# Binding of the per-sequence DMA semaphores to their Python names in the gated pool and dilated attention encoder

A Trainium2 kernel in raw Bass, reviewed for correctness before it was run.

## The reference

~~~python
import math
import jax, jax.numpy as jnp
from jax import lax
import numpy as np
D_MODEL = 1024
BATCH = 1
SEQ = 1024
DEPTH = 1
DEC_BATCH = 1
DEC_SEQ = 1024
PAST_LEN = 128
HEAD_DIM = 64
HEADS_PER_GROUP = 4
ATTN_PATTERNS = ((128, 1), (512, 4), (2048, 16))
N_ATTN_HEADS = HEADS_PER_GROUP * len(ATTN_PATTERNS)
ATTN_WIDTH = N_ATTN_HEADS * HEAD_DIM
ATTN_OUT_WIDTH = HEADS_PER_GROUP * HEAD_DIM
ROPE_DIM = HEAD_DIM // 4
ROPE_THETA = 500000.0
POOL_WINDOWS = (2, 4, 8, 16)
POOL_WIDTH = D_MODEL // 2
POOL_GROUP = POOL_WIDTH // len(POOL_WINDOWS)
IN_WIDTH = POOL_WIDTH + 3 * ATTN_WIDTH
D_FF = -(-8 * D_MODEL // (3 * 256)) * 256
BLOCK_Q = 64
NORM_EPS = 1e-6
kernel_name = "gated_pool_dilated_attn_encoder"
def rmsnorm(x, g):
    xf = x.astype(jnp.float32)
    y = xf * lax.rsqrt(jnp.mean(xf * xf, axis=-1, keepdims=True) + NORM_EPS) * g.astype(jnp.float32)
    return y.astype(x.dtype)
def partial_rope(t, pos):
    half = ROPE_DIM // 2
    inv = jnp.asarray(ROPE_THETA ** (-np.arange(half, dtype=np.float32) / half), dtype=jnp.float32)
    ang = pos[:, None] * inv[None, :]
    cos = jnp.cos(ang)[None, :, None, :]
    sin = jnp.sin(ang)[None, :, None, :]
    tf = t.astype(jnp.float32)
    x1 = tf[..., :half]
    x2 = tf[..., half:ROPE_DIM]
    rot = jnp.concatenate([x1 * cos - x2 * sin, x2 * cos + x1 * sin, tf[..., ROPE_DIM:]], axis=-1)
    return rot.astype(t.dtype)
def pool_mixer(u, maps, scale):
    B, S, _ = u.shape
    uf = u.astype(jnp.float32)
    c = jnp.pad(jnp.cumsum(uf, axis=1), ((0, 0), (1, 0), (0, 0)))
    pos = np.arange(S)
    outs = []
    for g, w in enumerate(POOL_WINDOWS):
        sl = slice(g * POOL_GROUP, (g + 1) * POOL_GROUP)
        lo = np.clip(pos - w // 2, 0, S)
        hi = np.clip(pos + w // 2, 0, S)
        cnt = jnp.asarray((hi - lo).astype(np.float32))[None, :, None]
        cg = c[..., sl]
        outs.append((cg[:, hi] - cg[:, lo]) / cnt - uf[..., sl])
    pooled = jnp.stack(outs, axis=2)
    mixed = jnp.einsum('bsgc,gcd->bsgd', pooled, maps.astype(jnp.float32)).reshape(B, S, POOL_WIDTH)
    return (mixed * scale.astype(jnp.float32)).astype(u.dtype)
def dilated_window_attention(q, k, v, window, dilation):
    B, S, H, E = q.shape
    d = dilation
    n = S // d
    R = (window // 2) // d
    qb = math.gcd(n, BLOCK_Q)
    nb = n // qb
    span = qb + 2 * R
    def to_sub(t):
        return t.reshape(B, n, d, H, E).transpose(0, 2, 1, 3, 4)
    qs = to_sub(q).reshape(B, d, nb, qb, H, E)
    pad = ((0, 0), (0, 0), (R, R), (0, 0), (0, 0))
    kp = jnp.pad(to_sub(k), pad)
    vp = jnp.pad(to_sub(v), pad)
    kidx = np.arange(nb)[:, None] * qb + np.arange(span)[None, :]
    kb = kp[:, :, kidx]
    vb = vp[:, :, kidx]
    s = jnp.einsum('bdnqhe,bdnkhe->bdnhqk', qs, kb, preferred_element_type=jnp.float32) * (E ** -0.5)
    rel = np.arange(span)[None, :] - R - np.arange(qb)[:, None]
    key_sub = kidx - R
    mask = (np.abs(rel) <= R)[None] & ((key_sub >= 0) & (key_sub < n))[:, None, :]
    s = jnp.where(jnp.asarray(mask)[None, None, :, None], s, -jnp.inf)
    m = jnp.max(s, axis=-1, keepdims=True)
    p = jnp.exp(s - m)
    den = jnp.sum(p, axis=-1, keepdims=True)
    o = jnp.einsum('bdnhqk,bdnkhe->bdnqhe', p, vb.astype(jnp.float32)) / den.transpose(0, 1, 2, 4, 3, 5)
    lse = (m + jnp.log(den))[..., 0].transpose(0, 1, 2, 4, 3)
    o = o.reshape(B, d, n, H, E).transpose(0, 2, 1, 3, 4).reshape(B, S, H, E)
    lse = lse.reshape(B, d, n, H).transpose(0, 2, 1, 3).reshape(B, S, H)
    return o, lse
def attention_branch(z_attn):
    B, S, _ = z_attn.shape
    q = z_attn[..., :ATTN_WIDTH].reshape(B, S, N_ATTN_HEADS, HEAD_DIM)
    k = z_attn[..., ATTN_WIDTH:2 * ATTN_WIDTH].reshape(B, S, N_ATTN_HEADS, HEAD_DIM)
    v = z_attn[..., 2 * ATTN_WIDTH:].reshape(B, S, N_ATTN_HEADS, HEAD_DIM)
    pos = jnp.arange(S, dtype=jnp.float32)
    q = partial_rope(q, pos)
    k = partial_rope(k, pos)
    outs, lses = [], []
    for g, (w, dil) in enumerate(ATTN_PATTERNS):
        hs = slice(g * HEADS_PER_GROUP, (g + 1) * HEADS_PER_GROUP)
        o, l = dilated_window_attention(q[:, :, hs], k[:, :, hs], v[:, :, hs], w, dil)
        outs.append(o)
        lses.append(l)
    outs = jnp.stack(outs, axis=0)
    alpha = jax.nn.softmax(jnp.stack(lses, axis=0), axis=0)
    merged = jnp.sum(alpha[..., None] * outs, axis=0).reshape(B, S, ATTN_OUT_WIDTH)
    return merged.astype(z_attn.dtype)
def encoder_forward(x, norm_mix, w_in, pool_maps, pool_scale, w_up_pool, w_up_attn, w_gate, b_gate,
                    w_out, norm_ffn, w_ffn_gate, w_ffn_up, w_ffn_down, norm_final):
    for l in range(DEPTH):
        h = rmsnorm(x, norm_mix[l])
        z = h @ w_in[l]
        a = pool_mixer(z[..., :POOL_WIDTH], pool_maps[l], pool_scale[l]) @ w_up_pool[l]
        b = attention_branch(z[..., POOL_WIDTH:]) @ w_up_attn[l]
        gates = jax.nn.sigmoid(h @ w_gate[l] + b_gate[l])
        g_a = gates[..., :D_MODEL]
        g_b = gates[..., D_MODEL:]
        x = x + (g_a * a + g_b * b) @ w_out[l]
        h = rmsnorm(x, norm_ffn[l])
        x = x + (jax.nn.silu(h @ w_ffn_gate[l]) * (h @ w_ffn_up[l])) @ w_ffn_down[l]
    return rmsnorm(x, norm_final)
def setup_inputs(seed: int = 0) -> dict:
    key = jax.random.key(seed)
    ks = jax.random.split(key, 18)
    f32 = jnp.float32
    def dense(k, shape, fan_in):
        return jax.random.normal(k, shape, f32) * (fan_in ** -0.5)
    def gain(k, shape):
        return 1.0 + 0.05 * jax.random.normal(k, shape, f32)
    return {
        "x_prompt": jax.random.normal(ks[0], (BATCH, SEQ, D_MODEL), f32),
        "x_sample": jax.random.normal(ks[1], (DEC_BATCH, DEC_SEQ, D_MODEL), f32),
        "norm_mix": gain(ks[2], (DEPTH, D_MODEL)),
        "w_in": dense(ks[3], (DEPTH, D_MODEL, IN_WIDTH), D_MODEL),
        "pool_maps": dense(ks[4], (DEPTH, len(POOL_WINDOWS), POOL_GROUP, POOL_GROUP), POOL_GROUP),
        "pool_scale": gain(ks[5], (DEPTH, POOL_WIDTH)),
        "w_up_pool": dense(ks[6], (DEPTH, POOL_WIDTH, D_MODEL), POOL_WIDTH),
        "w_up_attn": dense(ks[7], (DEPTH, ATTN_OUT_WIDTH, D_MODEL), ATTN_OUT_WIDTH),
        "w_gate": dense(ks[8], (DEPTH, D_MODEL, 2 * D_MODEL), D_MODEL),
        "b_gate": 0.02 * jax.random.normal(ks[9], (DEPTH, 2 * D_MODEL), f32),
        "w_out": dense(ks[10], (DEPTH, D_MODEL, D_MODEL), D_MODEL),
        "norm_ffn": gain(ks[11], (DEPTH, D_MODEL)),
        "w_ffn_gate": dense(ks[12], (DEPTH, D_MODEL, D_FF), D_MODEL),
        "w_ffn_up": dense(ks[13], (DEPTH, D_MODEL, D_FF), D_MODEL),
        "w_ffn_down": dense(ks[14], (DEPTH, D_FF, D_MODEL), D_FF),
        "norm_final": gain(ks[15], (D_MODEL,)),
    }
def reference(x_prompt, x_sample, norm_mix, w_in, pool_maps, pool_scale, w_up_pool, w_up_attn, w_gate, b_gate,
              w_out, norm_ffn, w_ffn_gate, w_ffn_up, w_ffn_down, norm_final):
    y_prompt = encoder_forward(x_prompt, norm_mix, w_in, pool_maps, pool_scale, w_up_pool, w_up_attn, w_gate,
                               b_gate, w_out, norm_ffn, w_ffn_gate, w_ffn_up, w_ffn_down, norm_final)
    y_sample = encoder_forward(x_sample, norm_mix, w_in, pool_maps, pool_scale, w_up_pool, w_up_attn, w_gate,
                               b_gate, w_out, norm_ffn, w_ffn_gate, w_ffn_up, w_ffn_down, norm_final)
    return (y_prompt, y_sample)
_drawn_inputs = setup_inputs
def setup_inputs(seed=0):
    import zlib
    import numpy as np
    out = dict(_drawn_inputs(seed))
    spreads = {}
    factors = {'b_gate': 8.0}
    for name, (base, spread) in spreads.items():
        noise = np.random.default_rng([zlib.crc32(name.encode()), seed]).standard_normal(out[name].shape)
        drawn = base * np.exp(spread * noise) if base else spread * noise
        out[name] = __import__('jax').numpy.asarray(drawn.astype(out[name].dtype))
    for name, factor in factors.items():
        out[name] = (out[name] * factor).astype(out[name].dtype)
    return out
~~~

## The kernel before

This version failed with a semaphore race:

~~~text
SemaphoreRace: SP (I-648) waits for semaphore $194 v_in >= 288, which can be met by SP (I-622) (incremented it to 272), SP (I-626) (incremented it to 288) and also by SP (I-638) (incremented it to 304), SP (I-642) (incremented it to 320): on hardware the wait may pass after either.
~~~

Parts that the change does not touch are left out, as marked.

~~~python
from contextlib import ExitStack
import numpy as np
import concourse.bass as bass
from concourse import mybir
F32 = mybir.dt.float32
F32R = mybir.dt.float32r
ALU = mybir.AluOpType
ACT = mybir.ActivationFunctionType
AX_X = mybir.AxisListType.X
P = 128
SEQS, T, D = 2, 1024, 1024
KD = D // P
TT = T // P
H2 = 512
HEAD, HPG, GROUPS = 64, 4, 3
DIL = (1, 4, 8)
RADIUS = 64
AW = HEAD * HPG * GROUPS
PW = 512
POOL_GROUPS = 4
FF = 2816
FF_TILES = FF // P
EPS = 1e-6
ROPE_HALF, THETA = 8, 500000.0
REC = 2 * HEAD + 4
UNITS = 2 * TT
BIG = 3.0e38
CREDIT = {"bank_full": 3, "w_ready": 1, "p_ready": 1, "y_sum": 1, "y_ready": 2, "x_added": 8,
          "out_stored": 16, "prod_done": 1, "t_ready": 1}
N_V = (9, 8, 8)
N_LOADS = tuple(T // DIL[g] // P for g in range(1, GROUPS))
PER_SEQ = {
# ... lines 33 to 39 left out
    "mix_made": 16, "tr_full": 28, "shi_ready": 28, "s_ready": 28,
    "t_made": 88, "thi_ready": 209, "t_ready": 209, "prod_done": 209, "p1_copied": 22, "sums_done": 110,
    "silu_done": 44, "ff_done": 44, "fhi_ready": 22, "flo_ready": 22,
    "down_full": 27, "stores_seen": 2,
}
DMA_SEMS = {"tab_in": 3, "gmix_in": 1, "gffn_in": 1, "gfin_in": 1, "out_stored": 8}
DMA_SEMS.update({f"x_in{t}": 2 for t in range(TT)})
DMA_SEMS.update({"wraw_in0": 11, "wraw_in1": 11, "ff_stored": FF_TILES, "f_in0": 11, "f_in1": 11})
DMA_SEMS.update({f"wd_in{r}": n for r, n in enumerate((14, 14, 14, 13))})
DMA_SEMS.update({"rec_in0": 8, "rec_in1": 8, "v_stored": N_V[1] + N_V[2], "v_in": sum(N_LOADS)})
DMA_SEMS.update({f"o_stored{n}": 12 for n in range(4)})
PER_SEQ.update(DMA_SEMS)
# ... lines 52 to 88 left out
PARTS = [p for g in range(GROUPS) for p in cut(g)] + [[], [], []]
def done(first, last):
    return [job for p in PARTS[max(first, 0):last + 1] for job, k in p if k == KD - 1]
LAST = (GROUPS - 1) * UNITS
POOL_DVE = {LAST + 4: [("add", 3, 0, 1)], LAST + 5: [("add", 3, 2, 3)], LAST + 6: [("mean", 3)],
# ... lines 94 to 96 left out
POOL_ACT = {LAST + 7: 3, LAST + 11: 2, LAST + 14: 1}
MIX_ORDER = (1, 3, 2, 0)
# ... lines 99 to 101 left out
V_LOADS = {}
# ... lines 103 to 150 left out
        else:
            bank = j % 2 if j < 8 else 2 + j % 2
        if j < 8:
            self.take(("proj", g, j), bank, "rope_read", 8 * g + j + 1)
        else:
            self.take(("proj", g, j), bank, "v_ready", sum(N_V[:g]) + j - 8 + 1)
    def take(self, name, bank, sem, count):
        self.fills[bank] += 1
        self.job[name] = (bank, self.fills[bank])
        self.before[name] = self.reader[bank]
        self.reader[bank] = (sem, count)
GATE_STEPS, GATE_FILLS = 4, 4
GATE_FIRST, GATE_NEXT = ("a", "b", "up", "up", "a", "b"), ("up", "a", "b", "up", "a", "b")
GATE_BANK = {"up": 0, "a": 4, "b": 6}
PLAN = Plan()
PRODUCTS = (("A11", 0, True), ("S2", 1, True), ("A12", 0, False), ("S3", 2, True), ("S1", 3, True),
            ("A22", 2, False), ("S4", 3, False))
PARTS_OF_H = ("A11", "A12", "S2", "S1", "S3", "A22", "S4")
FF_PAIRS = FF_TILES
N_PROD = 7 * FF_PAIRS
RING = 4
KC = FF_TILES // 2
ROUNDS = ((0, 0, range(8)), (0, 1, range(8)), (1, 0, range(8)), (1, 1, range(6)), (1, 1, range(6, 8)))
N_OPS = N_PROD + KC * len(ROUNDS)
def down_op(m):
    r, k = divmod(m - N_PROD, KC)
    c, n, tiles = ROUNDS[r]
    return r, k, c * KC + k, n, tiles
CHUNKS = []
for _g in range(GROUPS):
    _first = [(0, ("q", _g, 0), ("proj", _g, 2 if _g == 0 else 1)), (1, ("k", _g, 0), ("proj", _g, 3))]
    _second = [(0, ("q", _g, 1), ("proj", _g, 5)), (1, ("k", _g, 1), ("proj", _g, 7))]
    _v = [(2 + _h, ("v", _g, _h), ("proj", _g, 7 + N_V[_g])) for _h in range(2)]
    CHUNKS += _first + (_second + _v if _g == 0 else _v + _second)
CHUNKS += [(0, ("u", 3), ("u", 6)), (1, ("u", 2), ("u", 4)), (2, ("maps", 1), ("mix", 5)),
           (3, ("maps", 0), ("mix", 1)), (0, ("u", 1), ("u", 2)), (1, ("u", 0), ("u", 0))]
F_PROJ, F_GATE = sum(c[0] == 0 for c in CHUNKS), 3
D_PROJ = sum(c[0] == 2 for c in CHUNKS)
F_TOTAL = F_PROJ + F_GATE * GATE_STEPS
D_TOTAL = D_PROJ + GATE_STEPS
RAW_PROJ = len(CHUNKS) // 2
DVE_STEPS = 129
RAW_TOTAL = RAW_PROJ + 5 * GATE_STEPS
def order(g, j):
    if g == 0 and j < 4:
        return j % 2, j // 2
    return j // 2, j % 2
class Chain:
    def __init__(self, eng, sem):
        self.eng, self.sem, self.base, self.n = eng, sem, 0, 0
    def link(self, ins):
        self.n += 1
        ins.then_inc(self.sem, 1)
        self.eng.wait_ge(self.sem, self.base + self.n)
    def enter(self, i, per):
        saved = (self.base, self.n)
        self.base, self.n = self.base + self.n + i * per, 0
        return saved
    def leave(self, saved, steps, per):
        assert self.n == per, ("steps in the loop", self.n, per)
        self.base, self.n = saved[0], saved[1] + steps * per
def encoder(nc, x, w_in, maps, w_up_pool, w_up_attn, w_gate, w_out, w_fg, w_fu, w_fd,
            norm_mix, norm_ffn, norm_final, pool_scale, b_gate,
            rope, masks, diag, ident, edge, scratch, v_rows, ff_rows, out):
    ctx = ExitStack()
    with ctx:
        def sem(name):
            return ctx.enter_context(nc.semaphore(name))
        base = 16512
        def at(name, offset, shape, dt=F32):
            return nc.alloc_sbuf_tensor_at(name, [P] + shape, dt, offset=base + offset)
        h_hi, h_lo = at("h_hi", 0, [KD, T], F32R), at("h_lo", 32768, [KD, T], F32R)
        SLOT = 65536
        w_hi = [at(f"w_hi{s}", SLOT + 8192 * s, [D], F32R) for s in range(4)]
        w_lo = [at(f"w_lo{s}", SLOT + 8192 * s + 4096, [D], F32R) for s in range(4)]
        raw = [at(f"raw{r}", SLOT + 32768 + 4096 * r, [D]) for r in range(2)]
        XR = SLOT + 40960
        X = at("X", XR, [TT, D])
        qk = [at("qk_even", XR, [4, T]), at("qk_odd", XR + 16384, [4, T])]
        U = at("U", XR + 16384, [POOL_GROUPS, T + 16])
        YR = XR + 32768
        y_hi = [at(f"y_hi{j}", YR + 8192 * j, [T], F32R) for j in range(2)]
        y_lo = [at(f"y_lo{j}", YR + 8192 * j + 4096, [T], F32R) for j in range(2)]
        rope_sb = at("rope_sb", YR, [2, T])
        rec = [at("rec0", XR, [4, 6, REC]), at("rec1", YR + 512, [4, 6, REC])]
        masks_sb, diag_sb = at("masks_sb", YR + 8192, [3, 256]), at("diag_sb", YR + 11264, [P])
        MR = YR + 16384
        V = [at("V_even", MR, [11, 256]), at("V_odd", MR + 11264, [8, 256])]
        pool_hi, pool_lo = at("pool_hi", MR + 11264, [T], F32R), at("pool_lo", MR + 15360, [T], F32R)
        masked = at("masked", MR + 19456, [2, 256])
        prob = at("prob", MR + 21504, [2, 2, 256])
        probT = at("probT", MR + 25600, [4, P])
        r_sh, r_c, r_s = (at(f"rope_t{i}", MR + 27648 + 2048 * i, [H2]) for i in range(3))
        o_st = at("o_st", MR + 33792, [4, REC])
        pw0, pw1, pooled = (at("pw0", MR + 35904, [1040]), at("pw1", MR + 40064, [1040]),
                            at("pooled", MR + 44224, [T]))
        mix_hi, mix_lo = at("mix_hi", MR, [4, T], F32R), at("mix_lo", MR + 16384, [4, T], F32R)
        m_hi, m_lo = at("m_hi", MR + 32768, [2, T], F32R), at("m_lo", MR + 40960, [2, T], F32R)
        squares, xn = at("squares", MR, [D]), at("xn", MR + 4096, [2, D])
        gain, g_fin = at("gain", MR + 12288, [D]), at("g_fin", MR + 4096, [D])
        x_first = at("x_first", MR + 16384, [TT, D])
        SR = MR + 49152
        s_at = {b: 16384 * n if n < 4 else MR + 16384 * (n - 4) for n, b in enumerate(PARTS_OF_H)}
        S_hi = {b: at(f"S_hi_{b}", o, [4, H2], F32R) for b, o in s_at.items()}
        S_lo = {b: at(f"S_lo_{b}", o + 8192, [4, H2], F32R) for b, o in s_at.items()}
        xn2 = [at(f"xn2_{p}", SLOT + o, [2, D]) for p, o in enumerate((0, 8192, 0, 24576))]
        mixed = [at(f"mixed{c}", YR + 4096 * c, [H2]) for c in range(4)]
        gain2, squares2 = at("gain2", SLOT + 36864, [D]), at("squares2", SR, [D])
        wraw = [at("wraw0", SLOT + 8192, [8, 2, P]), at("wraw1", SLOT + 32768, [8, 2, P])]
        t1, t2 = at("t1", SLOT, [4, P]), at("t2", SLOT + 2048, [4, P])
        t_hi = [at(f"t_hi{r}", SLOT + 16384 + 4096 * r, [H2], F32R) for r in range(RING)]
        t_lo = [at(f"t_lo{r}", SLOT + 18432 + 4096 * r, [H2], F32R) for r in range(RING)]
        act_f = [at(f"act_f{r}", YR + 8192 * r, [2, 2, H2]) for r in range(2)]
        u2, v1 = [at(f"u2_{r}", SR + 2048 * r, [H2]) for r in range(2)], at("v1", SR + 4096, [H2])
        f_at = [8192 * k for k in range(8)] + [YR, YR + 8192, SLOT + 8192]
        f_hi = [at(f"f_hi{k}", o, [2, H2], F32R) for k, o in enumerate(f_at)]
        f_lo = [at(f"f_lo{k}", o + 4096, [2, H2], F32R) for k, o in enumerate(f_at)]
        f_raw = [at(f"f_raw{r}", MR + 4096 * r, [2, H2]) for r in range(2)]
        wd = [at(f"wd{r}", SLOT + o, [H2]) for r, o in enumerate((4096, 6144, 0, 2048))]
        act_t = at("act_t", SR, [3, H2])
        off = [SR + 6144]
        def small(name, shape):
            n = int(np.prod(shape)) * 4
            o = off[0]
            off[0] = o + (n + 31) // 32 * 32
            return at(name, o, shape)
        ident_sb = small("ident_sb", [P])
        p_scale, b_g, edge_sb = small("p_scale", [4]), small("b_g", [16]), small("edge_sb", [4, 16])
        zero, eps, b_now = small("zero", [1]), small("eps", [1]), small("b_now", [2])
        warm = small("warm", [1])
        ss, std, rstd, mx = small("ss", [TT]), small("std", [TT]), small("rstd", [TT]), small("mx", [2])
        mn, den, rden = (at(name, SR + 64 * i, [16]) for i, name in enumerate(("mn", "den", "rden")))
        d3, e3, wden, coef = (at(name, SR + 192 * (i + 1), [3, 16]) for i, name in enumerate(("d3", "e3", "wden", "coef")))
        assert base + off[0] <= nc.sbuf_usable_end
        ps = ctx.enter_context(nc.psum_tensor("ps", [P, 8, H2], F32))
        bank_full = [sem(f"bank_full{b}") for b in range(8)]
        raw_in = [sem(f"raw_in{r}") for r in range(2)]
        w_ready = [sem(f"w_ready{s}") for s in range(4)]
        w_hi_done, zeroed, eps_set, const_in, dve_chain = (
            sem(n) for n in ("w_hi_done", "zeroed", "eps_set", "const_in", "dve_chain"))
        sems = {name: sem(name) for name in PER_SEQ}
        (ss_ready, std_ready, xn_ready, hhi_ready, h_ready, rope_read, qk_ready, v_ready, s_read,
         negmax_ready, p_ready, pt_ready, o_ready, u_ready, pooled_ready, pool_hi_ready, pool_ready, mix_read,
         mix_hi_ready, mixed_ready, diff_ready, weight_ready, merged, mhi_ready, mT_ready, a_read, b_read, sig_ready, y_sum, yhi_ready,
         y_ready, x_added, fin_ready, bias_ready, mix_made, tr_full, shi_ready, s_ready, t_made, thi_ready, t_ready,
         prod_done, p1_copied, sums_done, silu_done, ff_done, fhi_ready, flo_ready, down_full, stores_seen, tab_in, gmix_in, gffn_in, gfin_in, out_stored, v_stored, v_in, ff_stored) = (
            sems[name] for name in PER_SEQ if not name[-1].isdigit())
        x_in = [sems[f"x_in{t}"] for t in range(TT)]
        rec_in = [sems[f"rec_in{t}"] for t in range(2)]
        o_stored = [sems[f"o_stored{t}"] for t in range(4)]
        wraw_in, f_in = ([sems[f"{name}{r}"] for r in range(2)] for name in ("wraw_in", "f_in"))
        wd_in = [sems[f"wd_in{r}"] for r in range(4)]
        def filled(s, b, n):
            return s * PLAN.total[b] + (CREDIT["bank_full"] + n)
        def split_by(s, slot, n):
            return s * (F_TOTAL if slot < 2 else D_TOTAL) + (CREDIT["w_ready"] + n)
        x_t = x.rearrange("s (t p) d -> s t p d", p=P)
        out_t = out.rearrange("s (t p) d -> s t p d", p=P)
        block = ctx.enter_context(nc.Block())
        @block.sync
        def _(sp):
            def cols(w):
                return w.rearrange("(k p) c -> p k c", p=P)
            w_in_c, w_gate_c = cols(w_in), cols(w_gate)
            upp_c, upa_c, fg_c, fu_c = cols(w_up_pool), cols(w_up_attn), cols(w_fg), cols(w_fu)
            w_out_r = w_out.rearrange("(k p) c -> k p c", p=P)
            w_fd_r = w_fd.rearrange("(k p) c -> k p c", p=P)
            maps_c = maps.rearrange("g c d -> c g d")
            def r3(r, n):
                return raw[r][:, 0:n * P].rearrange("p (k c) -> p k c", c=P)
            def raws_free(s, i, r):
                cols_split = sp.snap(s * F_TOTAL + (i * F_GATE + (F_PROJ + 1)))
                rows_split = sp.snap(s * D_TOTAL + (i + (D_PROJ + 1)))
                sp.wait_ge(w_ready[r], cols_split)
                sp.wait_ge(w_ready[2 + r], rows_split)
            def load_x(s, tiles):
                for t in tiles:
                    sp.dma_start(x_first[:, t, :], x_t[s, t]).then_inc(x_in[t], 16)
            def load_records(s, q0, q1):
                for t in range(TT):
                    sp.dma_start(rec[t // 4][:, t % 4, q0:q1, :],
                                 scratch[q0:q1, t * P:(t + 1) * P, :].rearrange("q t c -> t q c")
                                 ).then_inc(rec_in[t // 4], 16)
            def gate_chunks(s, i, kinds):
                for n, kind in enumerate(kinds):
                    j, r = n // 3, n % 2
                    if n < 2:
                        raws_free(s, i, r)
                    else:
                        sp.wait_ge(w_ready[r], split_by(s, r, i * F_GATE + (F_PROJ + n // 2)))
                    if kind == "up":
                        col = bass.ds(i * 256 + P * j, P)
                        sp.dma_start(r3(r, 4), upp_c[:, :, col]).then_inc(raw_in[r], 16)
                        sp.dma_start(raw[r][:, 4 * P:6 * P].rearrange("p (k c) -> p k c", c=P),
                                     upa_c[:, :, col]).then_inc(raw_in[r], 16)
                    else:
                        col = bass.ds(i * 256 + (P * j + (D if kind == "b" else 0)), P)
                        sp.dma_start(r3(r, 8), w_gate_c[:, :, col]).then_inc(raw_in[r], 16)
                    if n == 1 and kinds is GATE_FIRST:
                        scores_read = sp.snap(due("s_read", s, GROUPS * UNITS))
                        sp.wait_ge(s_read, scores_read)
                        load_records(s, 0, 4)
                        for q in range(4):
                            stored = sp.snap(due(f"o_stored{q}", s, 12))
                            sp.wait_ge(o_stored[q], stored)
                        load_records(s, 4, 6)
                if kinds is GATE_FIRST:
                    u_read = sp.snap(due("mixed_ready", s, POOL_GROUPS))
                    sp.wait_ge(mixed_ready, u_read)
                    records_read = sp.snap(due("mT_ready", s, 4))
                    sp.wait_ge(mT_ready, records_read)
                    for t in range(TT):
                        sp.dma_start(X[:, t, :], x_t[s, t]).then_inc(x_in[t], 16)
                for j in range(2):
                    sp.wait_ge(w_ready[j], split_by(s, j, i * F_GATE + (F_PROJ + 3)))
                    sp.dma_start(raw[j][:, :], w_out_r[i * 2 + j]).then_inc(raw_in[j], 16)
            with sp.Fori(0, SEQS) as s:
                done = [0] * 4
                load_x(s, [0])
                sp.dma_start(gain[:, :], norm_mix.partition_broadcast(P)).then_inc(gmix_in, 16)
                load_x(s, [1])
                for c, (slot, what, _) in enumerate(CHUNKS):
                    r, kind = c % 2, what[0]
                    if c == 1:
                        load_x(s, [2])
                    if c == 2:
                        load_x(s, range(3, TT))
                        y_used = sp.snap(due("x_added", s, 0))
                        sp.wait_ge(x_added, y_used)
                        for dst, src in ((rope_sb[:, :, :], rope), (masks_sb[:, :, :], masks), (diag_sb[:, :], diag)):
                            sp.dma_start(dst, src).then_inc(tab_in, 16)
                    if c < 2:
                        sp.wait_ge(t_ready, due("t_ready", s, 0))
                    else:
                        before = CHUNKS[c - 2][0]
                        sp.wait_ge(w_ready[before], split_by(s, before, done[before]))
                    done[slot] += 1
                    if kind == "u":
                        src, dst = w_in_c[:, :, P * what[1]:P * what[1] + P], r3(r, 8)
                    elif kind == "maps":
                        src, dst = maps_c[:, 2 * what[1]:2 * what[1] + 2, :], r3(r, 2)
                    elif kind == "v":
                        at_c = PW + 2 * AW + 256 * what[1]
                        src = w_in_c[:, 4 * what[2]:4 * what[2] + 4, at_c:at_c + 256]
                        dst = raw[r][:, :].rearrange("p (k c) -> p k c", c=256)
                    else:
                        at_c = PW + (AW if kind == "k" else 0) + 256 * what[1] + P * what[2]
                        src, dst = w_in_c[:, :, at_c:at_c + P], r3(r, 8)
                    sp.dma_start(dst, src).then_inc(raw_in[r], 16)
                gate_chunks(s, 0, GATE_FIRST)
                with sp.Fori(1, GATE_STEPS) as i:
                    gate_chunks(s, i, GATE_NEXT)
                def load_pair(n):
                    r, w = n % 2, (fg_c, fu_c)[n % 2]
                    if n == 0:
                        sp.wait_ge(tr_full, due("tr_full", s, 14))
                    elif n == 1:
                        sp.wait_ge(xn_ready, due("xn_ready", s, 16))
                    else:
                        sp.wait_ge(t_ready, due("t_ready", s, 7 * (n - 1)))
                    sp.dma_start(wraw[r][:, :, :, :], w[:, :, n // 2 * 256:n // 2 * 256 + 256]
                                 .rearrange("p k (j c) -> p k j c", c=P)).then_inc(wraw_in[r], 16)
                def store_step(i):
                    for j in range(2):
                        sp.wait_ge(ff_done, due("ff_done", s, 4 * i + (3 if j == 0 else 4)))
                        sp.dma_start(ff_rows[2 * i + j], act_f[i % 2][:, j, :, :].rearrange("p h c -> p (h c)")
                                     ).then_inc(ff_stored, 16)
                def load_down(m):
                    _, _, kt, n, _ = down_op(m)
                    r = (m - N_PROD) % 4
                    sp.wait_ge(t_ready, due("t_ready", s, max(m - 3, N_PROD - 7)))
                    sp.dma_start(wd[r][:, :], w_fd_r[kt][:, n * H2:(n + 1) * H2]).then_inc(wd_in[r], 16)
                def load_ff(kt):
                    r = kt % 2
                    if kt < 2:
                        sp.wait_ge(prod_done, due("prod_done", s, N_PROD - 2))
                    else:
                        sp.wait_ge(flo_ready, due("flo_ready", s, kt - 1))
                    sp.dma_start(f_raw[r][:, :, :], ff_rows[kt].rearrange("p (h c) -> p h c", h=2)).then_inc(f_in[r], 16)
                for n in range(2):
                    load_pair(n)
                for i in range(FF_PAIRS // 2):
                    for n in (2 * i + 2, 2 * i + 3):
                        if n < FF_PAIRS:
                            load_pair(n)
                    if i < FF_PAIRS // 2 - 1:
                        store_step(i)
                sp.wait_ge(ff_stored, due("ff_stored", s, FF_TILES - 4))
                sp.sem_inc(stores_seen, 1)
                for m in range(N_PROD, N_PROD + 4):
                    load_down(m)
# ... lines 442 to 444 left out
                for m in range(N_PROD + 4, N_OPS):
                    r, k = divmod(m - N_PROD, KC)
                    load_down(m)
                    if r == 1 and k == 2:
                        sp.wait_ge(ff_stored, due("ff_stored", s, FF_TILES))
                        sp.sem_inc(stores_seen, 1)
                    if r == 0 and 2 <= k - 2 < KC:
                        load_ff(k - 2)
# ... lines 453 to 459 left out
        def _(pool):
# ... lines 461 to 543 left out
            SPLITS = len(CHUNKS) + 8 * GATE_STEPS
            with pool.Fori(0, SEQS) as s:
                saved = chain.enter(s, SPLITS)
                last_use = {}
                for c, (slot, what, job) in enumerate(CHUNKS):
# ... lines 549 to 551 left out
                    else:
                        pool.wait_ge(prod_done, due("prod_done", s, 0))
                    last_use[slot] = job
                    split(s, c % 2, c // 2 + 1, slot, 2 * P if what[0] == "maps" else D)
# ... lines 556 to 568 left out
        def _(pe):
            for b in range(8):
                pe.sem_inc(bank_full[b], CREDIT["bank_full"])
            pe.sem_inc(prod_done, CREDIT["prod_done"])
            pe.wait_ge(const_in, 16 * 4)
            def col_job(bank, slot, half, ks, first, last, rhs=(h_hi, h_lo), w0=0, quarter=None):
# ... lines 575 to 695 left out
            def prob_v(s, unit):
# ... lines 697 to 701 left out
                elif u == 0:
                    pe.wait_ge(v_in, due("v_in", s, sum(N_LOADS[:g])))
                pe.wait_ge(pt_ready, due("pt_ready", s, unit + 1))
                bank = PLAN.job["o", unit][0]
# ... lines 706 to 807 left out
            def pair_products(s, n):
                i = n // 2
                for o, (part, b, begins) in enumerate(PRODUCTS):
# ... lines 811 to 817 left out
                    elif begins:
                        read = 4 * (i - 1) + b + 1
                        if n % 2:
                            pe.wait_ge(ff_done, due("ff_done", s, read))
                        else:
                            pe.wait_ge(silu_done, due("silu_done", s, read))
                    if b == 0 and not begins:
                        pe.wait_ge(p1_copied, due("p1_copied", s, n + 1))
                    elif not begins:
                        pe.wait_ge(sums_done, due("sums_done", s, 5 * n + b))
                    o_ps = ps[:, bank, :]
                    r = m % RING
                    for k in range(4):
# ... lines 831 to 834 left out
                        ins = nc.tensor.matmul(o_ps, wl, rh, start=False, stop=(k == 3), skip_group_check=True)
                    ins.then_inc(prod_done, 1)
            def down_products(s, m):
                r, k, kt, n, tiles = down_op(m)
                pe.wait_ge(t_ready, due("t_ready", s, m + 1))
                if r in (0, 2):
                    pe.wait_ge(flo_ready, due("flo_ready", s, kt + 1))
                slot = m % RING
                for t in tiles:
                    if k == 0 and r == 0:
                        if t < 4:
                            pe.wait_ge(silu_done, due("silu_done", s, 2 * FF_PAIRS))
                        else:
                            pe.wait_ge(ff_done, due("ff_done", s, 2 * FF_PAIRS))
                    elif k == 0:
                        added = {1: t + 1, 2: 8 + t + 1, 3: 16 + t + 1, 4: 16 + t + 1}[r]
# ... lines 851 to 857 left out
                    if t == tiles[-1]:
                        ins.then_inc(prod_done, 1)
                    elif k == KC - 1:
                        ins.then_inc(down_full, 1)
            with pe.Fori(0, SEQS) as s:
                normed(s, 1, first_queries)
# ... lines 864 to 886 left out
        def _(act):
            act.sem_inc(p_ready, CREDIT["p_ready"])
            act.sem_inc(out_stored, CREDIT["out_stored"])
            for dst, src in ((ident_sb[:, :], ident), (p_scale[:, :], pool_scale), (b_g[:, :], b_gate),
                             (edge_sb[:, :, :], edge)):
# ... lines 892 to 911 left out
            def operand_hi(s, m):
                r = m % RING
                if m < RING:
                    act.wait_ge(prod_done, due("prod_done", s, 0))
                else:
                    act.wait_ge(prod_done, due("prod_done", s, m - RING + 1))
                dst = t_hi[r][:, :]
                if m >= N_PROD:
# ... lines 920 to 935 left out
            def ff_hi(s, kt):
                k = kt % KC
                act.wait_ge(f_in[kt % 2], due(f"f_in{kt % 2}", s, kt // 2 + 1))
                if kt >= KC:
                    act.wait_ge(prod_done, due("prod_done", s, N_PROD + KC + k + 1))
                nc.scalar.copy(f_hi[k][:, :, :], f_raw[kt % 2][:, :, :]).then_inc(fhi_ready, 1)
            def silu(s, n, c):
                half, j = ((0, 0), (1, 1), (1, 0), (0, 1))[c]
                i = n // 2
                if c == 0:
                    act.wait_ge(prod_done, due("prod_done", s, 7 * n + 3))
                    if i >= 2:
                        act.wait_ge(ff_stored, due("ff_stored", s, 2 * (i - 2) + 2))
                else:
                    act.wait_ge(sums_done, due("sums_done", s, 5 * n + 2 + c))
                nc.scalar.activation(act_f[i % 2][:, j, half, :], ps[:, 4 * (n % 2) + c, :], ACT.Silu
                                     ).then_inc(silu_done, 1)
            def pair_act(s, n):
                act.wait_ge(prod_done, due("prod_done", s, 7 * n + 1))
                if n >= 2:
                    act.wait_ge(sums_done, due("sums_done", s, 5 * (n - 2) + 5))
                nc.scalar.copy(u2[n % 2][:, :], ps[:, 4 * (n % 2), :]).then_inc(p1_copied, 1)
                for o in range(7):
                    operand_hi(s, 7 * n + o + 4)
                    if n % 2 == 0 and o in (2, 4, 5, 6):
                        silu(s, n, (2, 4, 5, 6).index(o))
            def evict_v(s, g, v):
# ... lines 963 to 966 left out
                if g:
                    act.wait_ge(v_ready, due("v_ready", s, sum(N_V[:g]) + v + 1))
                    act.dma_start(v_rows[g - 1, v * P:(v + 1) * P, :], V[g % 2][:, v, :]).then_inc(v_stored, 16)
            def load_v(s, g):
                act.wait_ge(v_stored, due("v_stored", s, sum(N_V[1:g + 1])))
                n = N_LOADS[g - 1]
                for a in range(n):
                    act.dma_start(V[g % 2][:, a:TT:n, :],
                                  v_rows[g - 1].rearrange("(a i r) c -> a i r c", a=n, r=DIL[g])[a]
                                  ).then_inc(v_in, 16)
            def exp_unit(s, unit):
                wid = window(unit // UNITS, unit % TT)[1]
# ... lines 979 to 1018 left out
            with act.Fori(0, SEQS) as s:
# ... lines 1020 to 1088 left out
                act.wait_ge(w_ready[3], split_by(s, 3, D_TOTAL))
                act.dma_start(gain2[:, :], norm_ffn.partition_broadcast(P)).then_inc(gffn_in, 16)
                for p in range(4):
                    for t in (2 * p, 2 * p + 1):
# ... lines 1093 to 1106 left out
                for m in range(N_PROD, N_OPS):
# ... lines 1108 to 1114 left out
                    if r == 2 and k == 0:
                        act.wait_ge(flo_ready, due("flo_ready", s, FF_TILES))
                        act.dma_start(g_fin[:, :], norm_final.partition_broadcast(P)).then_inc(gfin_in, 16)
                for tiles in (range(6), range(6, 8)):
                    for t in tiles:
                        act.wait_ge(x_added, due("x_added", s, 16 * GATE_STEPS + 24 + t + 1))
                        stats(s, 2 * TT + t + 1, t)
                    for t in tiles:
                        act.wait_ge(fin_ready, due("fin_ready", s, t + 1))
                        act.dma_start(out_t[s, t], X[:, t, :]).then_inc(out_stored, 16)
            act.wait_ge(out_stored, due("out_stored", SEQS, 0))
        @block.vector
        def _(dve):
# ... lines 1128 to 1132 left out
            V_ = nc.vector
# ... lines 1134 to 1169 left out
            def pair_sums(s, n):
                b0, b1, b2, b3 = (ps[:, 4 * (n % 2) + b, :] for b in range(4))
                u, i = u2[n % 2], n // 2
                def times(b, c):
                    if n % 2:
                        half, j = ((0, 0), (1, 1), (1, 0), (0, 1))[c]
                        dve.wait_ge(silu_done, due("silu_done", s, 4 * i + c + 1))
                        if c:
                            dve.wait_ge(sums_done, due("sums_done", s, 5 * n + 2 + c))
                        a = act_f[i % 2][:, j, half, :]
                        V_.tensor_tensor(a, a, b, ALU.mult).then_inc(ff_done, 1)
                dve.wait_ge(p1_copied, due("p1_copied", s, n + 1))
                dve.wait_ge(prod_done, due("prod_done", s, 7 * n + 2))
                V_.tensor_tensor(u[:, :], u[:, :], b1, ALU.add).then_inc(sums_done, 1)
                dve.wait_ge(prod_done, due("prod_done", s, 7 * n + 3))
                times(b0, 0)
                dve.wait_ge(prod_done, due("prod_done", s, 7 * n + 4))
                dve.wait_ge(sums_done, due("sums_done", s, 5 * n + 1))
                V_.tensor_tensor(v1[:, :], u[:, :], b2, ALU.add).then_inc(sums_done, 1)
                dve.wait_ge(prod_done, due("prod_done", s, 7 * n + 5))
                dve.wait_ge(sums_done, due("sums_done", s, 5 * n + 2))
                V_.tensor_tensor(b1, v1[:, :], b3, ALU.add).then_inc(sums_done, 1)
                times(b1, 1)
                dve.wait_ge(prod_done, due("prod_done", s, 7 * n + 6))
                V_.tensor_tensor(b2, u[:, :], b2, ALU.add).then_inc(sums_done, 1)
                times(b2, 2)
                dve.wait_ge(prod_done, due("prod_done", s, 7 * n + 7))
                V_.tensor_tensor(b3, u[:, :], b3, ALU.add).then_inc(sums_done, 1)
                times(b3, 3)
            def ff_low(s, kt):
                k = kt % KC
                dve.wait_ge(fhi_ready, due("fhi_ready", s, kt + 1))
                V_.tensor_tensor(f_lo[k][:, :, :], f_raw[kt % 2][:, :, :], f_hi[k][:, :, :].bitcast(F32), ALU.subtract
                                 ).then_inc(flo_ready, 1)
            def round_rows(s, r):
                _, n, tiles = ROUNDS[r]
                for t in tiles:
                    if t == tiles[-1]:
                        dve.wait_ge(prod_done, due("prod_done", s, N_PROD + KC * (r + 1)))
                    else:
                        dve.wait_ge(down_full, due("down_full", s, sum(len(ROUNDS[q][2]) - 1 for q in range(r))
                                                   + t - tiles[0] + 1))
                    xs = X[:, t, n * H2:(n + 1) * H2]
# ... lines 1213 to 1317 left out
            with dve.Fori(0, SEQS) as s:
                saved = chain.enter(s, DVE_STEPS)
                dve.wait_ge(gmix_in, due("gmix_in", s, 1))
                norm1(s)
                dve.wait_ge(const_in, 16 * 4)
                dve.wait_ge(tab_in, due("tab_in", s, 3))
                dve.wait_ge(out_stored, due("out_stored", s, 0))
                for j in range(8):
                    rope_job(s, 0, j)
# ... lines 1327 to 1347 left out
                with dve.Fori(0, GATE_STEPS) as i:
# ... lines 1349 to 1367 left out
                    for rnd in range(2):
                        add_rows(s, i, PLAN.gate0, GATE_FILLS, 2, rnd)
                dve.wait_ge(gffn_in, due("gffn_in", s, 1))
                norm2(s)
                for n in range(FF_PAIRS):
# ... lines 1373 to 1381 left out
                round_rows(s, 3)
                dve.wait_ge(gfin_in, due("gfin_in", s, 1))
                final_norm(s, range(6))
                round_rows(s, 4)
# ... lines 1386 to 1408 left out
WEIGHTS = ("w_in", "pool_maps", "w_up_pool", "w_up_attn", "w_gate", "w_out", "w_ffn_gate", "w_ffn_up",
           "w_ffn_down", "norm_mix", "norm_ffn", "norm_final", "pool_scale", "b_gate")
COLUMNS = ("pool_scale", "b_gate")
def kernel(**inputs):
# ... lines 1413 to 1422 left out
    args = [nc.dram_tensor(n, a.shape, F32, kind="ExternalInput").ap() for n, a in arrays.items()]
    consts = [nc.inline_tensor(c, n).ap() for c, n in zip(constants(), ("rope", "masks", "diag", "ident", "edge"))]
    scratch = nc.dram_tensor("records", (2 * GROUPS, T, REC), F32, kind="Internal").ap()
    v_rows = nc.dram_tensor("v_rows", (GROUPS - 1, T, HPG * HEAD), F32, kind="Internal").ap()
    ff_rows = nc.dram_tensor("ff_rows", (FF_TILES, P, T), F32, kind="Internal").ap()
    out = nc.dram_tensor("out", (SEQS, T, D), F32, kind="ExternalOutput").ap()
# ... lines 1429 to 1433 left out
~~~

## The change

The per-sequence semaphores are created from the keys of `PER_SEQ` and unpacked in bulk into local variables. The change lists `ff_stored` before `v_stored` and `v_in`, so that the unpacking follows the order in which `DMA_SEMS` declares those keys. Each local variable then holds the semaphore of its own name, and its waits use the count that `due` keeps under that name.

~~~diff
--- before.py
+++ after.py
@@ -292,9 +292,9 @@
         (ss_ready, std_ready, xn_ready, hhi_ready, h_ready, rope_read, qk_ready, v_ready, s_read,
          negmax_ready, p_ready, pt_ready, o_ready, u_ready, pooled_ready, pool_hi_ready, pool_ready, mix_read,
          mix_hi_ready, mixed_ready, diff_ready, weight_ready, merged, mhi_ready, mT_ready, a_read, b_read, sig_ready, y_sum, yhi_ready,
          y_ready, x_added, fin_ready, bias_ready, mix_made, tr_full, shi_ready, s_ready, t_made, thi_ready, t_ready,
-         prod_done, p1_copied, sums_done, silu_done, ff_done, fhi_ready, flo_ready, down_full, stores_seen, tab_in, gmix_in, gffn_in, gfin_in, out_stored, v_stored, v_in, ff_stored) = (
+         prod_done, p1_copied, sums_done, silu_done, ff_done, fhi_ready, flo_ready, down_full, stores_seen, tab_in, gmix_in, gffn_in, gfin_in, out_stored, ff_stored, v_stored, v_in) = (
             sems[name] for name in PER_SEQ if not name[-1].isdigit())
         x_in = [sems[f"x_in{t}"] for t in range(TT)]
         rec_in = [sems[f"rec_in{t}"] for t in range(2)]
         o_stored = [sems[f"o_stored{t}"] for t in range(4)]
~~~

## The check

The check is the build for the chip, then a run in the instruction-level simulator with its race detector on. The run must end, and the outputs must be finite and agree with the reference within bounds. The ways it can end:

A. it passes
B. a data race: two accesses to the same memory (SBUF, PSUM or DRAM) that nothing orders, a PSUM bank conflict among them
C. a semaphore race: a wait that different increments can meet, or an increment or clear that is not ordered with a wait and can change what the wait sees
D. deadlock or hang: instructions wait on each other for ever, whether the build finds the cycle, the simulator stops, or the run times out
E. NaN or inf turns up in an output or on the way
F. wrong values: finite, but they differ from the reference by more than the check allows
G. a read of memory that was never written or still holds another tile's data, or an access out of bounds
H. the build refuses the kernel: no space, an operand or instruction that the hardware rules do not allow, or a check of the builder such as low-precision accumulation
I. the chip stops the program with an error

## The review, before the run

**The unpacking.** `DMA_SEMS` starts with `tab_in, gmix_in, gffn_in, gfin_in, out_stored`. Its updates then add `x_in*`, `wraw_in*`, `ff_stored`, `f_in*`, `wd_in*`, `rec_in*`, `v_stored`, `v_in` and `o_stored*`. Without the names that end in a digit, the tail is `out_stored, ff_stored, v_stored, v_in`, which is the new tuple. The number of names is unchanged, so the unpacking still builds.

**What the old order did.** Variable `v_stored` held the semaphore labelled `ff_stored`, `v_in` held `v_stored`, and `ff_stored` held `v_in`. This is a permutation of three distinct semaphores. All visible uses go through the variables, for both `then_inc` and `wait_ge`. The counts come from the string given to `due`, for example `sp.wait_ge(ff_stored, due("ff_stored", s, FF_TILES - 4))`. Increments and waits were therefore already paired, each with its own per-sequence total. Only the printed label was wrong. Unless a hidden line uses `sems[...]` for one of the three, the program is the same up to semaphore numbering.

**Reading the old message with that in mind.** The semaphore printed as `v_in` was the variable `ff_stored`. True `v_in` gets `sum(N_LOADS)` = 2 + 1 = 3 increments of 16 per sequence, or 48, and could not reach 320 in the first one. The value 288 is 16 × 18, and `FF_TILES - 4` is 18. The reported wait is the SP wait after the pair loop.

**Counting that wait.**
- `for i in range(FF_PAIRS // 2)` runs 11 trips.
- `if i < FF_PAIRS // 2 - 1: store_step(i)` stores on ten of them, two DMAs each. So 20 stores are issued before the wait, for a full count of 320.
- The wait asks for 288. ACT's `act.wait_ge(ff_stored, due("ff_stored", s, 2 * (i - 2) + 2))` at i = 9 proves 16 stores landed. That reaches SP through `silu_done` and `ff_done` before the last `store_step`.
- Stores 17 to 20 can all be in flight. Any increments worth 32 among them lift the count from 256 to 288.

The four increments in the message, to 272, 288, 304 and 320, are these stores. The Trainium skill's DMA page says completion is not FIFO per issuing engine, and that DMAs in flight on one semaphore can fill each other's count. Passing at 288 does not show that stores 17 and 18 landed. The change alters neither the threshold, the number of stores issued nor the semaphore they share.

**Other places.**
- ACT's wait in `silu` has a similar shape: it asks for 2i − 2 stores, while the two from step i − 1 may already be issued. The old run did not report it first, but it deserves suspicion too.
- The later SP wait, for `FF_TILES`, asks for 352, which is all 22 stores. It is unambiguous if the hidden lines issue the last two.
- `v_stored`: ACT waits for 8 and then 16 stores. `v_stored` is declared as `N_V[1] + N_V[2]` = 16. The pairing is unchanged.
- `v_in`: PE waits for `sum(N_LOADS[:g])`, giving 2 and then 3. Group 2's load is a different DMA on the same semaphore. The old run passed this phase under the other label.
- Bank use, SBUF offsets, shapes, dtypes and numerics are untouched. The old run reached SP's wait after the pair loop in the first sequence without a fault in them.
- Deadlock: no count changes, so no new wait becomes unreachable.

**Least trusted place:** `sp.wait_ge(ff_stored, due("ff_stored", s, FF_TILES - 4))`, a partial count with four stores possibly open. Waiting for all 20 issued stores, or giving the two `act_f` slots separate semaphores, would remove this ambiguity. The expected report is the same race, now labelled `ff_stored`.

Chances: A 3%, B 1%, C 93%, D 1%, E 0.3%, F 0.7%, G 0.4%, H 0.4%, I 0.2%.

Forecast: C

## The result

The version failed with a semaphore race.

~~~text
SemaphoreRace: SP (I-648) waits for semaphore $184 ff_stored >= 288, which can be met by SP (I-622) (incremented it to 272), SP (I-626) (incremented it to 288) and also by SP (I-638) (incremented it to 304), SP (I-642) (incremented it to 320): on hardware the wait may pass after either.
~~~

## The repair

A later version passed the same check. Against the failing version:

~~~diff
--- before.py
+++ after.py
@@ -34,23 +34,23 @@
     "rope_read": 24, "qk_ready": 24, "v_ready": sum(N_V), "s_read": 48, "negmax_ready": 48, "p_ready": 48,
     "pt_ready": 48, "o_ready": 48, "u_ready": 8, "pooled_ready": 4, "pool_hi_ready": 4, "pool_ready": 4,
     "mix_read": 8, "mix_hi_ready": 4, "mixed_ready": 4, "diff_ready": 2, "weight_ready": 2,
     "merged": 2, "mhi_ready": 4, "mT_ready": 4,
     "a_read": 16, "b_read": 16, "sig_ready": 32, "y_sum": 16, "yhi_ready": 16, "y_ready": 16,
     "x_added": 96, "fin_ready": 8, "bias_ready": 8,
     "mix_made": 16, "tr_full": 28, "shi_ready": 28, "s_ready": 28,
     "t_made": 88, "thi_ready": 209, "t_ready": 209, "prod_done": 209, "p1_copied": 22, "sums_done": 110,
     "silu_done": 44, "ff_done": 44, "fhi_ready": 22, "flo_ready": 22,
-    "down_full": 27, "stores_seen": 2,
+    "down_full": 27, "stores_seen": 3,
 }
 DMA_SEMS = {"tab_in": 3, "gmix_in": 1, "gffn_in": 1, "gfin_in": 1, "out_stored": 8}
 DMA_SEMS.update({f"x_in{t}": 2 for t in range(TT)})
-DMA_SEMS.update({"wraw_in0": 11, "wraw_in1": 11, "ff_stored": FF_TILES, "f_in0": 11, "f_in1": 11})
+DMA_SEMS.update({"wraw_in0": 11, "wraw_in1": 11, "ff_stored0": 12, "ff_stored1": 10, "f_in0": 11, "f_in1": 11})
 DMA_SEMS.update({f"wd_in{r}": n for r, n in enumerate((14, 14, 14, 13))})
 DMA_SEMS.update({"rec_in0": 8, "rec_in1": 8, "v_stored": N_V[1] + N_V[2], "v_in": sum(N_LOADS)})
 DMA_SEMS.update({f"o_stored{n}": 12 for n in range(4)})
 PER_SEQ.update(DMA_SEMS)
 def due(name, s, n):
     step = 16 if name in DMA_SEMS else 1
     return s * (PER_SEQ[name] * step) + (CREDIT.get(name, 0) + n * step)
 def v_tokens(g):
     if g:
@@ -287,24 +287,24 @@
         raw_in = [sem(f"raw_in{r}") for r in range(2)]
         w_ready = [sem(f"w_ready{s}") for s in range(4)]
         w_hi_done, zeroed, eps_set, const_in, dve_chain = (
             sem(n) for n in ("w_hi_done", "zeroed", "eps_set", "const_in", "dve_chain"))
         sems = {name: sem(name) for name in PER_SEQ}
         (ss_ready, std_ready, xn_ready, hhi_ready, h_ready, rope_read, qk_ready, v_ready, s_read,
          negmax_ready, p_ready, pt_ready, o_ready, u_ready, pooled_ready, pool_hi_ready, pool_ready, mix_read,
          mix_hi_ready, mixed_ready, diff_ready, weight_ready, merged, mhi_ready, mT_ready, a_read, b_read, sig_ready, y_sum, yhi_ready,
          y_ready, x_added, fin_ready, bias_ready, mix_made, tr_full, shi_ready, s_ready, t_made, thi_ready, t_ready,
-         prod_done, p1_copied, sums_done, silu_done, ff_done, fhi_ready, flo_ready, down_full, stores_seen, tab_in, gmix_in, gffn_in, gfin_in, out_stored, ff_stored, v_stored, v_in) = (
+         prod_done, p1_copied, sums_done, silu_done, ff_done, fhi_ready, flo_ready, down_full, stores_seen, tab_in, gmix_in, gffn_in, gfin_in, out_stored, v_stored, v_in) = (
             sems[name] for name in PER_SEQ if not name[-1].isdigit())
         x_in = [sems[f"x_in{t}"] for t in range(TT)]
         rec_in = [sems[f"rec_in{t}"] for t in range(2)]
         o_stored = [sems[f"o_stored{t}"] for t in range(4)]
-        wraw_in, f_in = ([sems[f"{name}{r}"] for r in range(2)] for name in ("wraw_in", "f_in"))
+        ff_stored, wraw_in, f_in = ([sems[f"{name}{r}"] for r in range(2)] for name in ("ff_stored", "wraw_in", "f_in"))
         wd_in = [sems[f"wd_in{r}"] for r in range(4)]
         def filled(s, b, n):
             return s * PLAN.total[b] + (CREDIT["bank_full"] + n)
         def split_by(s, slot, n):
             return s * (F_TOTAL if slot < 2 else D_TOTAL) + (CREDIT["w_ready"] + n)
         x_t = x.rearrange("s (t p) d -> s t p d", p=P)
         out_t = out.rearrange("s (t p) d -> s t p d", p=P)
         block = ctx.enter_context(nc.Block())
         @block.sync
@@ -408,19 +408,19 @@
                         sp.wait_ge(xn_ready, due("xn_ready", s, 16))
                     else:
                         sp.wait_ge(t_ready, due("t_ready", s, 7 * (n - 1)))
                     sp.dma_start(wraw[r][:, :, :, :], w[:, :, n // 2 * 256:n // 2 * 256 + 256]
                                  .rearrange("p k (j c) -> p k j c", c=P)).then_inc(wraw_in[r], 16)
                 def store_step(i):
                     for j in range(2):
                         sp.wait_ge(ff_done, due("ff_done", s, 4 * i + (3 if j == 0 else 4)))
                         sp.dma_start(ff_rows[2 * i + j], act_f[i % 2][:, j, :, :].rearrange("p h c -> p (h c)")
-                                     ).then_inc(ff_stored, 16)
+                                     ).then_inc(ff_stored[i % 2], 16)
                 def load_down(m):
                     _, _, kt, n, _ = down_op(m)
                     r = (m - N_PROD) % 4
                     sp.wait_ge(t_ready, due("t_ready", s, max(m - 3, N_PROD - 7)))
                     sp.dma_start(wd[r][:, :], w_fd_r[kt][:, n * H2:(n + 1) * H2]).then_inc(wd_in[r], 16)
                 def load_ff(kt):
                     r = kt % 2
                     if kt < 2:
                         sp.wait_ge(prod_done, due("prod_done", s, N_PROD - 2))
@@ -429,30 +429,32 @@
                     sp.dma_start(f_raw[r][:, :, :], ff_rows[kt].rearrange("p (h c) -> p h c", h=2)).then_inc(f_in[r], 16)
                 for n in range(2):
                     load_pair(n)
                 for i in range(FF_PAIRS // 2):
                     for n in (2 * i + 2, 2 * i + 3):
                         if n < FF_PAIRS:
                             load_pair(n)
                     if i < FF_PAIRS // 2 - 1:
                         store_step(i)
-                sp.wait_ge(ff_stored, due("ff_stored", s, FF_TILES - 4))
+                sp.wait_ge(ff_stored[0], due("ff_stored0", s, 10))
+                sp.sem_inc(stores_seen, 1)
+                sp.wait_ge(ff_stored[1], due("ff_stored1", s, 10))
                 sp.sem_inc(stores_seen, 1)
                 for m in range(N_PROD, N_PROD + 4):
                     load_down(m)
                 for kt in range(2):
                     load_ff(kt)
                 store_step(FF_PAIRS // 2 - 1)
                 for m in range(N_PROD + 4, N_OPS):
                     r, k = divmod(m - N_PROD, KC)
                     load_down(m)
                     if r == 1 and k == 2:
-                        sp.wait_ge(ff_stored, due("ff_stored", s, FF_TILES))
+                        sp.wait_ge(ff_stored[0], due("ff_stored0", s, 12))
                         sp.sem_inc(stores_seen, 1)
                     if r == 0 and 2 <= k - 2 < KC:
                         load_ff(k - 2)
                     if r == 1 and k < 2:
                         load_ff(KC - 2 + k)
                     if r == 1 and k >= 5:
                         load_ff(KC + k - 5)
                     if r == 2 and k + 6 < KC:
                         load_ff(KC + k + 6)
@@ -939,19 +941,19 @@
                 if kt >= KC:
                     act.wait_ge(prod_done, due("prod_done", s, N_PROD + KC + k + 1))
                 nc.scalar.copy(f_hi[k][:, :, :], f_raw[kt % 2][:, :, :]).then_inc(fhi_ready, 1)
             def silu(s, n, c):
                 half, j = ((0, 0), (1, 1), (1, 0), (0, 1))[c]
                 i = n // 2
                 if c == 0:
                     act.wait_ge(prod_done, due("prod_done", s, 7 * n + 3))
                     if i >= 2:
-                        act.wait_ge(ff_stored, due("ff_stored", s, 2 * (i - 2) + 2))
+                        act.wait_ge(ff_stored[i % 2], due(f"ff_stored{i % 2}", s, 2 * (i // 2)))
                 else:
                     act.wait_ge(sums_done, due("sums_done", s, 5 * n + 2 + c))
                 nc.scalar.activation(act_f[i % 2][:, j, half, :], ps[:, 4 * (n % 2) + c, :], ACT.Silu
                                      ).then_inc(silu_done, 1)
             def pair_act(s, n):
                 act.wait_ge(prod_done, due("prod_done", s, 7 * n + 1))
                 if n >= 2:
                     act.wait_ge(sums_done, due("sums_done", s, 5 * (n - 2) + 5))
                 nc.scalar.copy(u2[n % 2][:, :], ps[:, 4 * (n % 2), :]).then_inc(p1_copied, 1)
~~~

## Which parts matter

Each of these was run through the same check:

- only the part of the repair at lines 43 to 43 (from `"down_full": 27, "stores_seen": 2,`) of the failing version: failed with a semaphore race, as before
- only the part of the repair at lines 47 to 47 (from `DMA_SEMS.update({"wraw_in0": 11, "wraw_in1": 11, "ff_stored": FF_TILES`) of the failing version: was refused by the build ("ValueError: not enough values to unpack (expected 58, got 57) /   line 1429, in kernel: encoder(nc, *args, *consts, scratch, v_rows, ff_rows, out) /   line 292, in encoder: (ss_ready, std_ready, xn_ready, hhi_ready, h_ready, rope_read, qk_ready, v_ready, s_read,")
- only the part of the repair at lines 296 to 301 (from `prod_done, p1_copied, sums_done, silu_done, ff_done, fhi_ready, flo_re`) of the failing version: was refused by the build ("ValueError: too many values to unpack (expected 57) /   line 1429, in kernel: encoder(nc, *args, *consts, scratch, v_rows, ff_rows, out) /   line 292, in encoder: (ss_ready, std_ready, xn_ready, hhi_ready, h_ready, rope_read, qk_ready, v_ready, s_read,")
- the repair without its part at lines 43 to 43 (from `"down_full": 27, "stores_seen": 2,`) of the failing version: passed the check
- the repair without its part at lines 47 to 47 (from `DMA_SEMS.update({"wraw_in0": 11, "wraw_in1": 11, "ff_stored": FF_TILES`) of the failing version: was refused by the build ("ValueError: too many values to unpack (expected 57) /   line 1431, in kernel: encoder(nc, *args, *consts, scratch, v_rows, ff_rows, out) /   line 292, in encoder: (ss_ready, std_ready, xn_ready, hhi_ready, h_ready, rope_read, qk_ready, v_ready, s_read,")
- the repair without its part at lines 296 to 301 (from `prod_done, p1_copied, sums_done, silu_done, ff_done, fhi_ready, flo_re`) of the failing version: was refused by the build ("ValueError: not enough values to unpack (expected 58, got 57) /   line 1431, in kernel: encoder(nc, *args, *consts, scratch, v_rows, ff_rows, out) /   line 292, in encoder: (ss_ready, std_ready, xn_ready, hhi_ready, h_ready, rope_read, qk_ready, v_ready, s_read,")

## Why

**The fault.** One semaphore counts all feed-forward stores: `store_step` ends each `sp.dma_start` with `.then_inc(ff_stored, 16)`. After the pair loop SP executes `sp.wait_ge(ff_stored, due("ff_stored", s, FF_TILES - 4))`. That asks for fewer stores than SP has issued on the semaphore by then.

**The arithmetic, first sequence.**
- `FF_TILES` is 2816 / 128 = 22, so the wait asks for 16 × 18 = 288.
- `store_step(i)` runs for i = 0 to 9 before the wait, two stores each. That is 20 stores, or 320.
- Stores 17 and 18 (step 8) account for 272 and 288. Stores 19 and 20 (step 9) account for 304 and 320.
- These are the four values the tool prints. Nothing on SP between them and the wait holds back step 9's increments, so the count can reach 288 before an earlier store has fully landed.

**What the change did.** The old unpacking bound the variable `ff_stored` to the semaphore named `v_in`. Counting `PER_SEQ` keys from `ff_stored` to `v_in` gives ten steps, which matches $184 and $194. The instruction numbers, threshold and incrementing stores are the same in both messages. The change corrected the label and left the race.

**What removes it.** The repair uses one semaphore per `act_f` slot: `.then_inc(ff_stored[i % 2], 16)`. Each visible wait then asks for every store issued so far on its semaphore.
- `sp.wait_ge(ff_stored[0], due("ff_stored0", s, 10))` covers steps 0, 2, 4, 6 and 8. `sp.wait_ge(ff_stored[1], due("ff_stored1", s, 10))` covers steps 1, 3, 5, 7 and 9. SP now waits for all 20 stores instead of 18.
- The last wait, 12 on `ff_stored[0]`, adds the two stores of step 10.
- In `silu`, ACT waits for `2 * (i // 2)` on `ff_stored[i % 2]`. At i = 8 that is 8 stores, from steps 0, 2, 4 and 6. Step 8's own stores need `ff_done` values that come after this `silu`, so they cannot fill the count.

This is a cure. The waits now prove that the named stores have landed.

**What the runs of parts decide.** The `stores_seen` total (2 to 3) has nothing to do with it: alone it failed as before, and the repair without it passed. The `DMA_SEMS` entries and the unpacking belong together. Either one alone, or the repair lacking either one, is refused by the build (57 names against 58). They carry the split but say nothing about which wait matters.

**Not settled.** The hunks for `store_step`, the two SP waits and ACT's wait were not run separately. The old ACT wait for `2 * (i - 2) + 2` stores may also ask for fewer stores than SP has issued, because no visible line keeps step i − 1's stores from being issued before it. The tool named only the SP wait, and nothing shown says why. Raising the SP wait alone to 20 stores is not run.

## On a chip

The Trainium skill's DMA page says that with two DMAs in flight on one semaphore the later one's early completions can fill the earlier one's count, and reports stale partitions from this in one test program on trn2. Between this wait and the full wait the visible code loads only `ff_rows[0]` to `ff_rows[10]`, stored in steps 0 to 5. These are among the first 16 stores, which the message takes as landed (two more lift the count to 288), so a stale load there is not to be expected. This is worked out from the code, the message and the page; no chip run is shown.

## The review in hindsight

The review was right on the letter, the wait and the label of the new message. The deciding step was to see that the old binding was a permutation used consistently by increments and waits. It then read 288 as 16 × 18, with 18 = `FF_TILES - 4`, and counted 20 stores issued before the wait.

It has one loose step. It says ACT's wait at i = 9 "proves 16 stores landed". That wait asks for 256, but step 8's two stores may already be issued, so its count alone does not show which stores have landed. The review's own later bullet, that this wait "has a similar shape", raises that doubt itself. The message still confines the stores in doubt at the SP wait to 17 to 20: any two of them lift the count to 288, so the first 256 are taken as landed. The forecast did not depend on this.

## What to carry to other kernels

Renaming or rebinding semaphores cannot cure a semaphore race if the same increments still feed the same waits; translate the label in the old message through the binding before choosing a repair. For each wait on a DMA semaphore, count the DMAs that may already be issued on it: a wait that asks for fewer does not by itself show which of them have landed. When a buffer has several slots, give each slot its own semaphore, so that a wait for a slot's earlier DMAs cannot be met by another slot's.
